# A change to a kernel

A Trainium2 kernel in raw Bass. Each change is traced through the code before it is run; then its result is given, and at the end why.

## The inputs

From the reference program:

~~~python
D_MODEL = 1024
BATCH = 1
SEQ = 256
DEPTH = 2
ATTN_HEADS = 8
HEAD_DIM = 64
ATTN_WIDTH = ATTN_HEADS * HEAD_DIM
CONV_GROUPS = 8
CONV_WIDTH = D_MODEL - ATTN_WIDTH
CONV_KERNEL = 31
MIX_IN = 3 * ATTN_WIDTH + 2 * CONV_WIDTH
ROPE_THETA = 10000.0
MOBA_BLOCK = 256
MOBA_TOPK = 3
MOBA_Q_CHUNK = 32
PEER_HEADS = 8
PEER_NKEYS = 128
PEER_EXPERTS = PEER_NKEYS * PEER_NKEYS
PEER_QDIM = 256
PEER_HALF = PEER_QDIM // 2
PEER_TOPK = 16
PEER_TOK_CHUNK = 128
DEEPNORM_ALPHA = (2 * DEPTH) ** 0.25
DEEPNORM_BETA = (8 * DEPTH) ** -0.25
LN_EPS = 1e-5
kernel_name = "hymba_moba_conformer_peer_deepnorm"
_drawn_inputs = setup_inputs
def setup_inputs(seed: int = 0) -> dict:
    key = jax.random.key(seed)
    ks = jax.random.split(key, 16)
    f32 = jnp.float32
    x = jax.random.normal(ks[0], (BATCH, SEQ, D_MODEL), f32)
    col_scale = jnp.concatenate([
        jnp.ones((2 * ATTN_WIDTH,), f32),
        jnp.full((ATTN_WIDTH,), DEEPNORM_BETA, f32),
        jnp.ones((2 * CONV_WIDTH,), f32)])
    w_in = jax.random.normal(ks[1], (DEPTH, D_MODEL, MIX_IN), f32) * D_MODEL ** -0.5 * col_scale
    conv_w = jax.random.normal(ks[2], (DEPTH, CONV_KERNEL, CONV_WIDTH), f32) * CONV_KERNEL ** -0.5
    conv_b = 0.01 * jax.random.normal(ks[3], (DEPTH, CONV_WIDTH), f32)
    conv_ln_g = 1.0 + 0.01 * jax.random.normal(ks[4], (DEPTH, CONV_WIDTH), f32)
    conv_ln_b = 0.01 * jax.random.normal(ks[5], (DEPTH, CONV_WIDTH), f32)
    w_out = jax.random.normal(ks[6], (DEPTH, D_MODEL, D_MODEL), f32) * D_MODEL ** -0.5 * DEEPNORM_BETA
    ln1_g = 1.0 + 0.01 * jax.random.normal(ks[7], (DEPTH, D_MODEL), f32)
    ln1_b = 0.01 * jax.random.normal(ks[8], (DEPTH, D_MODEL), f32)
    peer_wq = jax.random.normal(ks[9], (DEPTH, D_MODEL, PEER_HEADS * PEER_QDIM), f32) * D_MODEL ** -0.5
    peer_keys = jax.random.normal(ks[10], (DEPTH, PEER_HEADS, 2, PEER_NKEYS, PEER_HALF), f32) * PEER_HALF ** -0.5
    peer_u = jax.random.normal(ks[11], (DEPTH, PEER_EXPERTS, D_MODEL), f32) * D_MODEL ** -0.5
    peer_v = jax.random.normal(ks[12], (DEPTH, PEER_EXPERTS, D_MODEL), f32) * DEEPNORM_BETA
    ln2_g = 1.0 + 0.01 * jax.random.normal(ks[13], (DEPTH, D_MODEL), f32)
    ln2_b = 0.01 * jax.random.normal(ks[14], (DEPTH, D_MODEL), f32)
    return {"x": x, "w_in": w_in, "conv_w": conv_w, "conv_b": conv_b,
            "conv_ln_g": conv_ln_g, "conv_ln_b": conv_ln_b, "w_out": w_out,
            "ln1_g": ln1_g, "ln1_b": ln1_b, "peer_wq": peer_wq, "peer_keys": peer_keys,
            "peer_u": peer_u, "peer_v": peer_v, "ln2_g": ln2_g, "ln2_b": ln2_b}
def setup_inputs(seed=0):
    import zlib
    import numpy as np
    out = dict(_drawn_inputs(seed))
    spreads = {}
    factors = {'conv_b': 2.841, 'conv_ln_g': 3.419, 'conv_ln_b': 3.476}
    for name, (base, spread) in spreads.items():
        noise = np.random.default_rng([zlib.crc32(name.encode()), seed]).standard_normal(out[name].shape)
        drawn = base * np.exp(spread * noise) if base else spread * noise
        out[name] = __import__('jax').numpy.asarray(drawn.astype(out[name].dtype))
    for name, factor in factors.items():
        out[name] = (out[name] * factor).astype(out[name].dtype)
    return out
~~~

## The kernel

This version passes the check below. Parts that the changes do not touch are left out, as marked.

~~~python
from contextlib import ExitStack
import numpy as np
import concourse.bass as bass
from concourse import mybir
P = 128
SEQ, D, DEPTH = 256, 1024, 2
HEADS, DH = 8, 64
AW = HEADS * DH
CW = D - AW
TAPS = 31
PH, NK, TOPK = 8, 128, 16
HC = 2 * PH
# ... lines 13 to 18 left out
KC = D // P
CT = CW // P
PAIRS = HEADS // 2
HALF = D // 2
AG0 = 0
QKV0 = AG0 + 2 * CT
WO0 = QKV0 + 3 * (KC // 2)
WQ0 = WO0 + KC
U0 = WQ0 + HC
V0 = U0 + NK
TILES = V0 + NK
RING = 4
HI_LEAD, LO_LEAD = 3, 2
WHI_LEAD, WLO_LEAD = 2, 1
GROUP = 8
GROUPS = SEQ // GROUP
GROUP_TILES = NK // 2 // GROUPS
TURN_GROUPS = RING // GROUP_TILES
PE_SHARE = 8
DVE_TAPS = ((0, 0, 3, 2, 4, 3, 4, 3), (9, 9, 9, 8, 8, 5, 9, 9))
PE_TAPS = (5, 5, 5, 5, 5, 5, 5, 4)
assert sum(map(sum, DVE_TAPS)) == 3 * TAPS - PE_SHARE and sum(PE_TAPS) == TAPS + PE_SHARE
PROBS_RING = 4
TURNS = NK // RING
LAST = TURNS - 1
# ... lines 44 to 50 stand in the diff
C_RESTS = (1, 0, 1)
PARTS = 3
SEG = NK // 2
WIDE, NARROW = 4, 4
WIDE_SUMS = WIDE * TOPK
SUMS = WIDE_SUMS + (TOPK - WIDE) * NARROW
assert (WIDE + 1) * (NARROW + 1) > TOPK
DVE_STEPS = 505
class Signal:
    def __init__(self, ctx, nc, name, per_layer, unit=1, primed=0):
        self.sem = ctx.enter_context(nc.semaphore(name))
        self.per_layer, self.unit, self.primed = per_layer, unit, primed
        self.one = (self.sem, unit)
    def __call__(self, layer, k):
        return self.sem, (layer * self.per_layer + k + self.primed) * self.unit
class Steps:
    def __init__(self, engine, sem, base, per_turn):
        self.engine, self.sem, self.per_turn = engine, sem, per_turn
        self.base, self.n = base, 0
    def __call__(self, instruction):
        instruction.then_inc(self.sem, 1)
        self.n += 1
        return self.n
    def settle(self, n=None):
        self.engine.wait_ge(self.sem, self.base + (self.n if n is None else n))
    def settle_alone(self, held):
        self.settle()
        self.engine.sem_inc(held, 1)
    def turn(self, i, per_turn):
        return Steps(self.engine, self.sem, self.base + self.n + i * per_turn, per_turn)
# ... lines 81 to 83 left out
def build(nc, x_in, stream, keys_t, conv_p, ln_p, rope, causal, x1_dram, out):
# ... lines 85 to 88 left out
    ds = bass.ds
    ctx = ExitStack()
    with ctx:
# ... lines 92 to 100 left out
        hi = place("hi", [P, RING, D], f32r)
        lo = place("lo", [P, RING, D], f32r)
# ... lines 103 to 114 left out
        xt = place("xt", [P, KC, 2, SEQ], f32r)
# ... lines 116 to 120 left out
        h = place("h", [P, NK * SEQ])
        assert used[0] <= nc.sbuf_top, used[0]
        h_blocks = h[:, :].rearrange("p (b t) -> p b t", t=SEQ)
        def inside(name, at, shape, dt=f32):
            assert at + int(np.prod(shape[1:])) * 4 <= NK * SEQ * 4
# ... lines 126 to 147 left out
        mixed = inside("mixed", 104448, [P, KC, 2, SEQ], f32r)
        res = inside("residual", 120832, [P, TT, D])
        qp_t = inside("peer_q_t", 19968, [P, HC, SEQ])
        keys_sb = inside("keys_sb", 67584, [P, HC, NK])
        s_at = (NK * 3 // 4) * SEQ * 4
        s_sb = inside("scores", s_at, [P, TT * HC * NK])
        t0 = s_at + TT * HC * NK * 4
        top_iu = inside("top_index_u", t0 + 2048, [P, TT, HC, TOPK], u32)
        sg_rest = inside("topk_rest", t0 + 4096, [P, TT, TOP_GROUPS, NK])
# ... lines 157 to 180 left out
        bank = [ctx.enter_context(nc.psum_tensor(f"bank{n}", [P, 512], f32)) for n in range(8)]
        acc_banks = bank[0:4]
        ring_banks = bank[4:8]
# ... lines 184 to 187 left out
        def signal(name, per_layer, unit=1, primed=0):
            return Signal(ctx, nc, name, per_layer, unit, primed)
# ... lines 190 to 192 left out
        tile_used = signal("tile_used", TILES, primed=RING)
# ... lines 194 to 196 left out
        x_ready = signal("x_ready", 2 * TT, primed=2 * TT)
        xt_used = signal("first_chunks_used", 1)
# ... lines 199 to 216 left out
        var_ps, var_done = signal("conv_var_ps", 1), signal("conv_var_done", 1)
        std_done, normed = signal("conv_std_done", 1), signal("conv_normed", CT)
        silu_done = signal("silu_done", CT)
        ln_var, ln_root = signal("ln_var", 2 * TT), signal("ln_root", 2 * TT)
        x1_ready = signal("x1_ready", 2 * TT)
        x1_kept, x1_back = signal("x1_in_dram", TT, 16), signal("x1_back", TT, 16)
        diags_made, conv_ps = signal("tap_diagonals_made", TAPS + PE_SHARE), signal("conv_ps", 2)
        conv_out = signal("conv_ps_out", 2)
        qp_done, sp_ps = signal("peer_q_done", HC), signal("peer_scores_ps", TT * 4)
        s_done = signal("peer_scores_done", TT * 4)
# ... lines 227 to 238 stand in the diff
        dve_steps = ctx.enter_context(nc.semaphore("dve_steps"))
        block = ctx.enter_context(nc.Block())
        @block.sync
        def _(sp):
            def load(turn, rows, j):
                sp.wait_ge(*lo_done[j](0, turn))
                sp.dma_start(raw[:, j, :], stream[ds((RING * rows + j) * P, P), :])\
                  .then_inc(*raw_in[j].one)
            sp.dma_start(raw[:, 0, :], stream[0:P, :]).then_inc(*raw_in[0].one)
            for t in range(TT):
# ... lines 249 to 253 left out
            for layer in range(DEPTH):
                first = layer * turns
                with sp.Fori(first + 1, first + attn) as turn:
                    for j in range(RING):
                        load(turn, turn, j)
                for turn, rows in ((attn, conv), (conv, attn)):
                    for j in range(RING):
                        load(first + turn, first + rows, j)
                with sp.Fori(first + conv + 1, first + turns + (layer + 1 < DEPTH)) as turn:
# ... lines 263 to 272 left out
        def _(pool):
# ... lines 274 to 283 left out
              .then_inc(*consts_made.one)
            with pool.Fori(0, DEPTH) as layer:
                def w_rest(i, j):
                    pool.wait_ge(*whi_done(layer, RING * i + (j + 1)))
                    nc.gpsimd.tensor_tensor(
                        ws[:, j, 1, :], h[:, ds(i * (RING * SEQ) + j * SEQ, SEQ)],
                        ws[:, j, 0, :].bitcast(f32), ALU.subtract).then_inc(*wlo_done.one)
                with pool.Fori(0, TURNS) as i:
                    for j in range(RING):
                        w_rest(i, j)
# ... lines 294 to 301 stand in the diff
                    act.wait_ge(*raw_in[j](layer, turn + 1))
                    act.wait_ge(*tile_used(layer, RING * turn + (j - RING + 1)))
                    nc.scalar.activation(hi[:, j, :], raw[:, j, :], ACT.Copy).then_inc(*hi_done.one)
                def x_heads(done):
                    for c in range(4):
                        act.wait_ge(*xt_ps(layer, done + c + 1))
                        nc.scalar.activation(
                            xt[:, 2 * c:2 * c + 2, 0, :],
                            ring_banks[c][:, :].rearrange("p (k t) -> p k t", k=2), ACT.Copy)\
                          .then_inc(*xt_hi.one)
# ... lines 312 to 319 left out
                act.dma_start(conv_sb[:, :, :], conv_p[ds(layer * P, P), :])\
                   .then_inc(*conv_in.one)
                act.dma_start(rope_sb[:, :, :, :], rope).then_inc(*params_in.one)
                act.dma_start(ln1_g[:, :], ln_p[ds(layer * 4, 1), :].to_broadcast([P, D]))\
                   .then_inc(*params_in.one)
                act.dma_start(ln1_b[:, :], ln_p[ds(layer * 4 + 1, 1), :].to_broadcast([P, D]))\
                   .then_inc(*params_in.one)
                def qk_transposed(c):
                    act.wait_ge(*qk_ps(layer, c + 1))
                    nc.scalar.activation((q_t, k_t)[c // 2][:, 2 * (c % 2):2 * (c % 2) + 2, :],
                                         acc_banks[c][:, :]
                                         .rearrange("p (k t) -> p k t", k=2),
                                         ACT.Copy).then_inc(*qk_done.one)
                diagonals = ([(diag2, 2, tap) for tap in range(PE_SHARE)]
                             + [(diag, 3, tap) for tap in range(TAPS)])
                for n in range(AG0, QKV0):
                    head(0, n + HI_LEAD)
                    c = (n - AG0) // 2
                    if (n - AG0) % 2:
                        act.wait_ge(*tile_used(layer, n + 1))
# ... lines 340 to 343 left out
                    for dst, c, tap in diagonals[6 * (n - AG0 - 1):6 * (n - AG0)] if n > AG0 else ():
                        nc.scalar.activation(dst[:, tap, :], ident[:, :], ACT.Copy,
# ... lines 346 to 352 left out
                for m in range(KC):
# ... lines 354 to 356 left out
                    if m == KC - 1:
# ... lines 358 to 361 left out
                def probs_transposed(g):
                    act.wait_ge(*pt_ps(layer, g + 1))
                    nc.scalar.activation(p_t[:, g % PROBS_RING, :], pt_bank[:, 0:3 * P], ACT.Copy)\
                      .then_inc(*pt_done.one)
                def pv_heads(pair):
                    act.wait_ge(*pv_ps(layer, pair + 1))
                    nc.scalar.activation(mixed[:, pair, 0, :], pv_bank[:, 0:SEQ], ACT.Copy)\
                      .then_inc(*mix_hi.one)
                def exps(g):
                    act.wait_ge(*max_done(layer, g + 1))
                    slot = g % PROBS_RING
                    for t, (c0, c1) in enumerate(((0, P), (P, 3 * P))):
                        nc.scalar.activation(pr[:, slot, c0:c1], score_banks[g % 2][:, c0:c1],
# ... lines 375 to 389 left out
                for c in range(CT):
# ... lines 391 to 396 left out
                    nc.scalar.activation(mixed[:, PAIRS + c, 0, :], sq[:, c, :], ACT.Copy)\
# ... lines 398 to 400 left out
                act.wait_ge(*tile_used(layer, WO0))
                for t in range(TT):
                    nc.scalar.activation(v_sb[:, t, :], bank[4 + t][:, :], ACT.Copy)\
# ... lines 404 to 415 left out
                act.dma_start(keys_sb[:, :, :], keys_t[ds(layer * P, P), :]).then_inc(*keys_in.one)
# ... lines 417 to 427 left out
                def score_group(c):
                    for t in range(TT):
                        act.wait_ge(*sp_ps(layer, TT * c + t + 1))
                        at = (t * HC + c * TOP_GROUPS) * NK
                        nc.scalar.activation(s_sb[:, at:at + TOP_GROUPS * NK],
                                             ring_banks[(TT * c + t) % 4][:, :], ACT.Copy)\
                          .then_inc(*s_done.one)
                for n in range(WQ0, U0):
                    head(0, n + HI_LEAD)
                    act.wait_ge(*tile_used(layer, n + 1))
                    nc.scalar.activation(qp_t[:, n - WQ0, :], acc_banks[(n - WQ0) % 4][:, 0:SEQ],
                                         ACT.Copy).then_inc(*qp_done.one)
# ... lines 440 to 446 stand in the diff
                            after_first()
# ... lines 448 to 457 stand in the diff
                nc.scalar.activation(gate[:, :, :, :], gate[:, :, :, :], ACT.Exp)\
                  .then_inc(*gate_exp.one)
                nc.scalar.preload_act_table(ACT.Gelu)
                with act.Fori(EXP_TURN, G_TURN) as i:
                    u_turn(i)
                act.wait_ge(*tables(layer, TT))
                with act.Fori(G_TURN, LAST) as i:
                    u_turn(i)
                def w_head(i, j):
                    i, j = i + j // RING, j % RING
                    act.wait_ge(*tile_used(layer, RING * i + (V0 + j - RING + 1)))
                    nc.scalar.activation(ws[:, j, 0, :], h[:, ds(i * (RING * SEQ) + j * SEQ, SEQ)],
                                         ACT.Copy).then_inc(*whi_done.one)
                def first_w_heads():
                    act.wait_ge(*w_done(layer, GROUPS))
                    act.wait_ge(*xt_used(layer, 1))
                    for b in range(WHI_LEAD):
# ... lines 475 to 480 stand in the diff
                        w_head(i, j + WHI_LEAD)
                with act.Fori(0, G_TURN - 1) as i:
                    v_turn(i)
                for j in range(RING):
                    head(G_TURN - 1 + V0 // RING, j + HI_LEAD)
                    if j + WHI_LEAD == RING:
                        act.wait_ge(*w_done(layer, 2 * GROUPS))
                    w_head(G_TURN - 1, j + WHI_LEAD)
                act.wait_ge(*x1_kept(layer, TT))
# ... lines 490 to 492 left out
                act.dma_start(ln2_g[:, :], ln_p[ds(layer * 4 + 2, 1), :].to_broadcast([P, D]))\
                   .then_inc(*ln2_in.one)
                act.dma_start(ln2_b[:, :], ln_p[ds(layer * 4 + 3, 1), :].to_broadcast([P, D]))\
                   .then_inc(*ln2_in.one)
                with act.Fori(G_TURN, LAST) as i:
                    v_turn(i)
                for j in range(RING):
                    if j + HI_LEAD < RING:
                        head(LAST + V0 // RING, j + HI_LEAD)
                    if j + WHI_LEAD < RING:
                        w_head(LAST, j + WHI_LEAD)
                nc.scalar.preload_act_table(ACT.Sqrt)
                root(1, 0)
                root(1, 1)
        @block.vector
        def _(dve):
            vec = nc.vector
            dve.wait_ge(*consts_made(0, 1))
            for n, half in enumerate((0, 0, 1, 0, 1)):
                vec.tensor_copy(key_block[:, n], iota[:, half * SEG:(half + 1) * SEG])\
                   .then_inc(*blocks_made.one)
            dve.wait_ge(*blocks_made(0, 5))
            for _ in range(2):
                dve.sem_inc(w_done.sem, 1)
            vec.tensor_copy(ident_b[:, :], ident[:, :]).then_inc(*masks_made.one)
            vec.tensor_copy(tri[:, :], tri_f[:, :]).then_inc(*masks_made.one)
            for t in range(TT):
                dve.wait_ge(*x_loaded[t](0, 1))
                dve.sem_inc(*x_ready.one)
                dve.sem_inc(*x_ready.one)
            with dve.Fori(0, DEPTH) as layer:
                step = Steps(dve, dve_steps, layer * DVE_STEPS, DVE_STEPS)
                def rest(turn, j):
                    turn, j = turn + j // RING, j % RING
# ... lines 527 to 532 stand in the diff
                        vec.tensor_tensor(xt[:, 2 * c:2 * c + 2, 1, :],
                                          ring_banks[c][:, :].rearrange("p (k t) -> p k t", k=2),
                                          xt[:, 2 * c:2 * c + 2, 0, :].bitcast(f32),
                                          ALU.subtract).then_inc(*xt_lo.one)
                def layer_norm(which, gain, shift, last):
                    for t in range(TT):
                        halves = [slice(c * HALF, (c + 1) * HALF) for c in range(2)]
                        if t < TT - 1:
                            dve.wait_ge(*first_summed(layer, which + 1))
                        else:
                            dve.wait_ge(*tile_used(layer, (WQ0, TILES)[which]))
                        summed = [step(vec.scalar_tensor_tensor(
                            res[:, t, cols], x[:, t, cols], ALPHA, acc_banks[2 * t + c][:, :],
                            ALU.mult, ALU.add)) for c, cols in enumerate(halves)]
# ... lines 547 to 563 left out
                        for c, cols in enumerate(halves):
                            vec.scalar_tensor_tensor(
                                x[:, t, cols], res[:, t, cols], ln_rstd[:, t:t + 1],
                                shift[:, cols], ALU.mult, ALU.add).then_inc(*last.one)
                step(vec.memset(u_pad[:, :, 0:TAPS - 1], 0.0))
                rest(0, AG0)
                x_rests(0)
                rest(0, AG0 + 1)
                tap, tap_step, tapped = [0, 0, PE_SHARE], [0, 0, 0], [0]
                def taps(count, chunks):
                    for _ in range(count):
# ... lines 575 to 579 left out
                        if n == 0:
                            tap_step[c] = step(vec.tensor_scalar(
                                acc[:, c, :], window, weight, conv_sb[:, c, TAPS:TAPS + 1],
                                ALU.mult, ALU.add))
                        else:
# ... lines 585 to 588 left out
                            tap_step[c] = step(vec.scalar_tensor_tensor(
                                acc[:, c, :], window, weight, acc[:, c, :], ALU.mult, ALU.add))
                        tap[c], tapped[0] = n + 1, c
                def rotate(banks, dst, before):
                    for t in range(TT):
# ... lines 594 to 608 left out
                        vec.tensor_tensor(dst[:, t, :], m1[:, :], m2[:, :], ALU.add)\
                           .then_inc(*rotated.one)
                for m, count in enumerate(DVE_TAPS[0]):
                    rest(0, AG0 + m + LO_LEAD)
# ... lines 613 to 616 left out
                    if m % 2:
# ... lines 618 to 621 left out
                        dve.sem_inc(*conv_u.one)
                for m, count in enumerate(DVE_TAPS[1]):
                    rest(0, QKV0 + m + LO_LEAD)
                    taps(count, 2 if m < 2 else 3)
                    if m == 5:
                        dve.wait_ge(*params_in(layer, 3))
                        dve.wait_ge(*tile_used(layer, QKV0 + 4))
                        rotate(bank[0:2], q_sb, 0)
                step.settle()
                dve.sem_inc(*acc_done.one)
# ... lines 632 to 639 left out
                def normalise(g):
# ... lines 641 to 643 left out
                    here = pr[:, g % PROBS_RING]
                    step(vec.tensor_scalar(here[:, 0:P], here[:, 0:P],
                                           row_inv[:, 2 * g:2 * g + 1], None, ALU.mult))
                    vec.tensor_scalar(here[:, P:3 * P], here[:, P:3 * P],
# ... lines 648 to 659 left out
                dve.wait_ge(*tile_used(layer, QKV0 + KC))
# ... lines 661 to 665 left out
                rest(0, WO0 - 2)
                dve.wait_ge(*var_ps(layer, 1))
                vec.tensor_scalar(rstd[:, 1, :], var_bank[:, 0:SEQ], EPS, None, ALU.add)\
# ... lines 669 to 675 left out
                rest(0, WO0 - 1)
# ... lines 677 to 680 left out
                rest(0, WO0)
# ... lines 682 to 684 left out
                for g in range(HEADS):
# ... lines 686 to 691 left out
                    if g < 3:
                        rest(0, WO0 + 1 + g)
                    elif g % 2:
                        rest(0, WO0 + PAIRS + g // 2 - 1)
                pv_rests(PAIRS - 1)
                rest(0, WQ0 - 1)
                layer_norm(0, ln1_g, ln1_b, x1_ready)
                rest(0, WQ0)
                x_rests(4)
                made = [WQ0 + 1]
# ... lines 702 to 707 stand in the diff
                        this = src if r == 0 else spare
                        low = slice(8 * r, 8 * r + 8)
                        for g in range(TOP_GROUPS):
                            step(vec.max(values(g)[:, low], this[:, g, :]))
                        more_rests(rests[2 * r])
                        step.settle_alone(dve_held)
                        for g in range(TOP_GROUPS):
                            if r == 0:
                                step(vec.match_replace(spare[:, g, :], values(g)[:, low],
                                                       this[:, g, :], LOWEST))
# ... lines 718 to 724 left out
                for c in range(SCORE_GROUPS):
                    for t in range(TT):
                        dve.wait_ge(*s_done(layer, TT * c + t + 1))
                        dve.sem_inc(dve_held, 1)
# ... lines 729 to 734 left out
                for i in range(PH // PAIR_HEADS):
                    for e in range(PAIR_HEADS):
                        g0 = 2 * (PAIR_HEADS * i + e)
                        sums = comb[:, TT * e:TT * e + TT, :]
                        for cols, a0, n_a, n_b in ((slice(0, WIDE_SUMS), 0, WIDE, TOPK),
                                                   (slice(WIDE_SUMS, SUMS), WIDE, TOPK - WIDE,
                                                    NARROW)):
                            first = top_v[:, :, g0, a0:a0 + n_a]
                            second = top_v[:, :, g0 + 1, 0:n_b]
                            shape = [P, TT, n_a, n_b]
                            step(vec.tensor_tensor(
                                sums[:, :, cols].rearrange("p t (a b) -> p t a b", b=n_b),
                                first[:, :, :, None].to_broadcast(shape),
                                second[:, :, None, :].to_broadcast(shape), ALU.add))
# ... lines 749 to 775 left out
                step(vec.tensor_scalar(whole(place_f), whole(narrow_f),
                                       float(WIDE - WIDE_SUMS // NARROW), None, ALU.add))
# ... lines 778 to 789 left out
                step(vec.tensor_tensor(whole(row_f), whole(row_f), whole(place_f), ALU.add))
                step.settle()
                step(vec.tensor_tensor(whole(col_f), whole(col_f), whole(narrow_f), ALU.add))
                step.settle_alone(dve_held)
                number = iota[:, 0:TOPK][:, None, None, :].to_broadcast([P, TT, TOPK, TOPK])
                for e in range(PH):
# ... lines 796 to 807 left out
                    for half, dst in enumerate((e1, e2)):
                        step.settle(step.n - 1)
                        step(vec.tensor_reduce(dst[:, :, e, :], hit[:, half], X, ALU.add))
# ... lines 811 to 813 left out
                step(vec.tensor_reduce(gate_sum[:, :, :].rearrange("p t g -> p (t g)"),
                                       gate[:, :, :, :].rearrange("p t g k -> p (t g) k"), X,
                                       ALU.add))
# ... lines 817 to 825 left out
                chosen_at = U0 + RING * CHOSEN_TURN
                assert made[0] <= chosen_at + LO_LEAD, made[0] - U0
                more_rests(chosen_at + LO_LEAD - made[0])
                dve.wait_ge(*x1_kept(layer, TT))
                for t in range(TT):
# ... lines 831 to 838 left out
                    for part in range(PARTS):
                        by_group = left.rearrange("p (g t) -> p g t", t=GROUP)
                        last = vec.tensor_copy(
                            gate_part[:, groups, part, :, :],
                            by_group[:, :, :, None].to_broadcast([P, P // GROUP, GROUP, 2]))
                        if part == PARTS - 1:
                            last.then_inc(*tables.one)
                            break
                        step(last)
                        step.settle()
                        step(vec.tensor_tensor(
                            gate_rest[:, part, :].rearrange("p (g t) -> p g t", t=GROUP), by_group,
                            gate_part[:, groups, part, :, 0], ALU.subtract))
                        step.settle()
                        left = gate_rest[:, part, :]
                    more_rests(RING // TT)
                    if t + 1 < TT:
# ... lines 856 to 864 stand in the diff
                def one_hots(seg, i, k):
                    tok = ds(i * (TURN_GROUPS * GROUP) + k * GROUP, GROUP)
                    shape = [P, GROUP, 3, SEG // 2, 2]
                    vec.tensor_tensor(
                        one_hot[:, :, :].rearrange("p t (n k e) -> p t n k e", n=3, e=2),
                        key_block[:, 2 * seg:2 * seg + 3].rearrange("p n (k e) -> p n k e", e=2)
                        [:, None, :, :, :].to_broadcast(shape),
                        i_t[:, tok][:, :, :, None, :].to_broadcast(shape),
                        ALU.is_equal).then_inc(*hot_done.one)
                def gated(seg, i, k):
                    dve.wait_ge(*hot_done(layer, seg * GROUPS + TURN_GROUPS * i + (k + 1)))
                    vec.tensor_tensor(
                        gated_a[:, :, :, :].rearrange("p n t (k e) -> p n t k e", e=2),
                        one_hot[:, :, 0:SEG].rearrange("p t (k e) -> p t k e", e=2)
                        [:, None, :, :, :].to_broadcast(pairs),
                        gate_part[:, ds(i * TURN_GROUPS + k, 1)]
                        .rearrange("p g n t e -> p (g n) t e")
                        [:, :, :, None, :].to_broadcast(pairs),
                        ALU.mult).then_inc(*gated_done.one)
                def gate_block(seg, i, k):
                    dve.wait_ge(*g_ps(layer, seg * GROUPS + TURN_GROUPS * i + (k + 1)))
                    here = h_blocks[:, seg * SEG:(seg + 1) * SEG,
                                    ds(i * (TURN_GROUPS * GROUP) + k * GROUP, GROUP)]
# ... lines 888 to 901 stand in the diff
                gated(0, 0, 0)
# ... lines 903 to 915 stand in the diff
                for j in range(RING - LO_LEAD):
                    rest(LAST + V0 // RING, j + LO_LEAD)
                dve.wait_ge(*x1_back(layer, TT))
                dve.wait_ge(*ln2_in(layer, 2))
                layer_norm(1, ln2_g, ln2_b, x_ready)
                assert step.n == DVE_STEPS, step.n
        @block.tensor
        def _(pe):
            mm = nc.tensor.matmul
            for _ in range(RING):
                pe.sem_inc(tile_used.sem, 1)
            pe.wait_ge(*consts_made(0, 1))
            with pe.Fori(0, DEPTH) as layer:
                def transpose_x(ready, before):
                    for t in range(TT):
                        for c in range(4):
                            if c % 2 == 0:
                                pe.wait_ge(*ready(layer, 2 * t + c // 2 + 1 - before))
                            for k in range(2):
                                last = nc.tensor.transpose(
                                    ring_banks[c][:, k * SEQ + t * P:k * SEQ + (t + 1) * P],
# ... lines 937 to 943 stand in the diff
                        w_hi, w_lo = hi[:, slot, k * P:(k + 1) * P], lo[:, slot, k * P:(k + 1) * P]
# ... lines 945 to 952 stand in the diff
                        dst, cols = banks[c][:, :], slice(col, col + HALF)
                        begin = first and n < len(banks)
                        end = final and n >= len(chunks) - len(banks)
                        mm(dst, stationary(0, t, k), hi[:, slot, cols], start=begin, stop=False)
                        mm(dst, stationary(0, t, k), lo[:, slot, cols], start=False, stop=False)
                        last = mm(dst, stationary(1, t, k), hi[:, slot, cols], start=False,
                                  stop=end)
                    return last
                def by_tile(slot, stationary, chunks, banks, first, final):
                    for t in range(TT):
                        last = tokens_by_tile(t, slot, stationary, chunks, banks[t], first, final)
                    last.then_inc(*tile_used.one)
                def last_tiles(wait, stationary):
                    for t in range(TT):
                        for j in range(RING):
                            if t == 0:
                                wait(j)
                            last = tokens_by_tile(
# ... lines 971 to 973 left out
                            if t == TT - 1:
                                last.then_inc(*tile_used.one)
                        if t == 0:
                            last.then_inc(*first_summed.one)
                def x_part(part, t, k):
                    return xt[:, k, part, t * P:(t + 1) * P]
# ... lines 980 to 983 left out
                def qk_transposed(c):
                    src = (q_sb, k_sb)[c // 2]
                    pe.wait_ge(*rotated(layer, 2 if c < 2 else 4))
                    for k in range(2):
                        pair = 2 * (c % 2) + k
                        for t in range(TT):
                            last = nc.tensor.transpose(
                                acc_banks[c][:, k * SEQ + t * P:k * SEQ + (t + 1) * P],
                                src[:, t, pair * P:(pair + 1) * P], ident[:, :])
                    last.then_inc(*qk_ps.one)
                def conv_pair(c):
                    for e in range(2):
                        n = AG0 + 2 * c + e
                        pe.wait_ge(*lo_done[n % RING](layer, n // RING + 1))
                        tile_by_x(n % RING, ag_banks[c][e][:, 0:SEQ],
                                  xt_before=0 if n == AG0 else None)
# ... lines 1000 to 1004 left out
                def conv_taps(count):
                    for c, tap, weights, n in conv_work[tapped[0]:tapped[0] + count]:
                        last = mm(conv_banks[c][:, 0:SEQ], weights[:, tap, :],
                                  u_pad[:, c, tap:tap + SEQ], start=tap == 0, stop=tap == n - 1)
                        if tap == n - 1:
                            last.then_inc(*conv_ps.one)
# ... lines 1011 to 1016 left out
                for m in range(KC):
# ... lines 1018 to 1024 left out
                    if m == KC - 2:
                        qk_transposed(0)
                        qk_transposed(1)
                def scores(g):
                    if g >= 2:
                        pe.wait_ge(*exp_done(layer, 2 * (g - 1)))
                    dst = score_banks[g % 2]
                    rows = slice(DH * (g % 2), DH * (g % 2) + DH)
                    mm(dst[:, 0:P], ident_b[:, :], tri[:, :], start=True, stop=False)
                    mm(dst[:, 0:P], q_t[rows, g // 2, 0:P], k_t[rows, g // 2, 0:P],
                       start=False, stop=True)
                    mm(dst[:, P:3 * P], q_t[rows, g // 2, P:2 * P], k_t[rows, g // 2, :],
                       start=True, stop=False)
                    mm(dst[:, 2 * P:3 * P], ident_b[:, :], tri[:, :], start=False, stop=True)\
                      .then_inc(*sc_ps.one)
                def probs_transposed(g):
# ... lines 1041 to 1043 left out
                    for c in range(3):
                        last = nc.tensor.transpose(pt_bank[:, c * P:(c + 1) * P],
                                                   pr[:, g % PROBS_RING, c * P:(c + 1) * P],
                                                   ident[:, :])
                    last.then_inc(*pt_ps.one)
                def weighted_values(pair):
                    if pair:
                        pe.wait_ge(*mix_lo(layer, pair))
                    for e in range(2):
# ... lines 1053 to 1055 left out
                        mm(pv_bank[rows, 0:SEQ], v_sb[:, 0, cols],
                           p_t[:, g % PROBS_RING, 0:2 * P], start=True, stop=False)
                        last = mm(pv_bank[rows, P:SEQ], v_sb[:, 1, cols],
                                  p_t[:, g % PROBS_RING, 2 * P:3 * P], start=False, stop=True)
                    last.then_inc(*pv_ps.one)
                def conv_project(c, t):
# ... lines 1062 to 1064 left out
                    last = tokens_by_tile(t, n % RING, mixed_part,
                                          [(PAIRS + c, 0, 0), (PAIRS + c, HALF, 1)],
                                          model_banks[t], c == 0, False)
                    if t == TT - 1:
                        last.then_inc(*tile_used.one)
# ... lines 1070 to 1073 left out
                for c in range(CT):
                    last = mm(mean_bank[:, 0:SEQ], ones[:, :], acc[:, c, :], start=c == 0,
                              stop=c == CT - 1)
                last.then_inc(*mean_ps.one)
# ... lines 1078 to 1081 left out
                for c in range(CT):
                    last = mm(var_bank[:, 0:SEQ], ones[:, :], sq[:, c, :], start=c == 0,
                              stop=c == CT - 1)
                last.then_inc(*var_ps.one)
# ... lines 1086 to 1106 left out
                def key_scores(c):
                    pe.wait_ge(*qp_done(layer, TOP_GROUPS * (c + 1)))
                    pe.wait_ge(*keys_in(layer, 1))
                    for t in range(TT):
                        if c >= 2:
                            pe.wait_ge(*s_done(layer, TT * (c - 2) + t + 1))
                        for k in range(TOP_GROUPS):
                            g = TOP_GROUPS * c + k
                            last = mm(ring_banks[(TT * c + t) % 4][:, k * NK:(k + 1) * NK],
                                      qp_t[:, g, t * P:(t + 1) * P], keys_sb[:, g, :],
                                      start=True, stop=True)
                        last.then_inc(*sp_ps.one)
                transpose_x(x1_ready, 0)
                for n in range(WQ0, U0):
                    pe.wait_ge(*lo_done[n % RING](layer, n // RING + 1))
                    if n >= WQ0 + 4:
                        pe.wait_ge(*qp_done(layer, n - WQ0 - 3))
                    tile_by_x(n % RING, acc_banks[(n - WQ0) % 4][:, 0:SEQ],
                              xt_before=4 if n == WQ0 else None)
                    if n > WQ0 and (n - WQ0) % TOP_GROUPS == 0:
# ... lines 1127 to 1134 stand in the diff
                    for t in range(GROUP):
                        dst = (acc_banks, ring_banks)[seg][k % 2][:, t * SEG:(t + 1) * SEG]
                        for part in range(PARTS):
                            last = mm(dst, one_hot[:, t, SEG:], gated_a[:, part, t, :],
                                      start=part == 0, stop=part == PARTS - 1)
                    last.then_inc(*g_ps.one)
                for j in range(RING):
                    pe.wait_ge(*s_done(layer, TT * (SCORE_GROUPS - 2) + j + 1))
                    u_tile(0, j)
                    if j == 0:
                        key_scores(SCORE_GROUPS - 1)
                with pe.Fori(1, CHOSEN_TURN) as i:
# ... lines 1147 to 1149 left out
                for t in range(TT):
                    for c, src in enumerate((e1, e2, gate)):
                        last = nc.tensor.transpose(
                            bank[t][:, c * P:(c + 1) * P],
                            src[:, t].rearrange("p g k -> p (g k)"), ident[:, :])
                    last.then_inc(*chosen_ps.one)
                with pe.Fori(CHOSEN_TURN, G_TURN) as i:
                    for j in range(RING):
                        u_tile(i, j)
                with pe.Fori(0, TURNS - G_TURN - 1) as i:
                    for j in range(RING):
                        if j % GROUP_TILES == 0:
                            gate_matrices(0, i, j // GROUP_TILES)
                        u_tile(i + G_TURN, j)
                for j in range(RING):
                    if j % GROUP_TILES == 0:
                        gate_matrices(0, TURNS - G_TURN - 1, j // GROUP_TILES)
                    u_tile(LAST, j, j == RING - 1)
                def v_part(j):
                    return lambda part, t, k: ws[:, j, part, t * P:(t + 1) * P]
                def v_turn(i, first=False, gates=False):
                    for j in range(RING):
                        if gates and j % GROUP_TILES == 0:
                            gate_matrices(1, i, j // GROUP_TILES)
                        v_ready(i, j)
                        by_tile(j, v_part(j), [(0, 0, 0), (0, HALF, 1)], model_banks,
                                first and j == 0, False)
# ... lines 1177 to 1183 stand in the diff
                with pe.Fori(G_TURN, LAST) as i:
                    v_turn(i)
                last_tiles(lambda j: v_ready(LAST, j), lambda part, t, j: v_part(j)(part, t, 0))
def rope_table():
    inv = np.power(np.float32(10000.0), -np.arange(0, DH, 2, dtype=np.float32) / DH)
    ang = np.arange(SEQ, dtype=np.float32)[:, None] * inv[None, :].astype(np.float32)
    cos, sin = np.cos(ang), np.sin(ang)
    both = np.stack([np.concatenate([cos, cos], 1), np.concatenate([-sin, sin], 1)], 1)
    return both.reshape(TT, P, 2, DH).transpose(1, 0, 2, 3).astype(np.float32)
def causal_table():
    tri = np.where(np.arange(P)[None, :] <= np.arange(P)[:, None], 0.0, MASKED)
    return np.concatenate([tri, np.zeros((P, P)), tri], 1).astype(np.float32)
def kernel(x, w_in, conv_w, conv_b, conv_ln_g, conv_ln_b, w_out, ln1_g, ln1_b,
# ... lines 1197 to 1201 left out
    ag = w_in[:, :, 3 * AW:].reshape(L, KC, P, 2, CT, P).transpose(0, 4, 3, 2, 1, 5)
    qkv = w_in[:, :, :3 * AW].reshape(L, KC // 2, 2, P, 3, AW).transpose(0, 4, 1, 3, 2, 5)
    wq = peer_wq.reshape(L, KC, P, HC, P).transpose(0, 3, 2, 1, 4)
    u = peer_u.reshape(L, NK, NK, KC, P).transpose(0, 1, 4, 3, 2)
# ... lines 1206 to 1208 left out
    keys_t = np.asarray(peer_keys).transpose(0, 4, 1, 2, 3).reshape(L * P, HC * NK)
# ... lines 1210 to 1226 left out
~~~

## The check

Each version is built for the chip and then run in the instruction-level simulator with its race detector on. The run must end, and the outputs must be finite and agree with the reference within bounds. A version can fail by a data race, a semaphore race, a deadlock, NaN or inf, wrong values, a read of memory that it has not written, or a refusal by the build. The simulator fills memory that was never written with NaN and refuses most reads of bytes that still belong to an earlier tile.

## Change 1, to the kernel above

~~~diff
--- before.py
+++ after.py
@@ -44,7 +44,8 @@
 TOP_GROUPS = 4
 SCORE_GROUPS = HC // TOP_GROUPS
 PAIR_HEADS = 2
-EXP_TURN, CHOSEN_TURN = 8, 11
+EXP_TURN, CHOSEN_TURN = 9, 13
+ADD_LAG, GELU_LAG = RING, RING - 1
 G_TURN = TURNS // 2
 A_RESTS = ((1, 0, 1, 0),) * 6 + ((1, 1, 1, 0),) * 2
 B_RESTS = (0, 1, 1, 0)
@@ -227,12 +228,14 @@
         best_done, gate_exp = signal("best_done", 1), signal("gate_exp", 1)
         chosen, chosen_ps = signal("chosen", 1), signal("chosen_t_ps", TT)
         tables = signal("chosen_tables", TT)
-        gelu_done = signal("gelu_done", NK, primed=RING)
+        u_half, u_added = signal("u_half_kept", NK), signal("u_added", NK, primed=RING)
+        gelu_done = signal("gelu_done", NK)
         hot_done, gated_done = signal("onehots_done", 2 * GROUPS), signal("gated_done", 2 * GROUPS)
         blocks_made = signal("key_blocks_made", 5)
         g_ps, w_done = signal("gate_matrix_ps", 2 * GROUPS), signal("w_done", 2 * GROUPS, primed=2)
         whi_done, wlo_done = signal("w_hi_done", NK), signal("w_lo_done", NK)
         out_done = signal("out_done", 1, 16)
+        act_held = ctx.enter_context(nc.semaphore("act_held"))
         pe_held = ctx.enter_context(nc.semaphore("pe_held"))
         dve_held = ctx.enter_context(nc.semaphore("dve_held"))
         pool_held = ctx.enter_context(nc.semaphore("pool_held"))
@@ -294,8 +297,6 @@
         @block.scalar
         def _(act):
             act.wait_ge(*consts_made(0, 1))
-            for _ in range(RING):
-                act.sem_inc(gelu_done.sem, 1)
             with act.Fori(0, DEPTH) as layer:
                 def head(turn, j):
                     turn, j = turn + j // RING, j % RING
@@ -440,7 +441,14 @@
                     if n > WQ0 and (n - WQ0) % TOP_GROUPS == 0:
                         score_group((n - WQ0) // TOP_GROUPS - 1)
                 nc.scalar.preload_act_table(ACT.Gelu)
-                def u_turn(i, before_last=None, after_first=None):
+                def u_block(i, j):
+                    return h[:, ds(i * (RING * SEQ) + j * SEQ, SEQ)]
+                def gelu(i, j):
+                    act.wait_ge(*u_added(layer, RING * i + (j + 1)))
+                    act.sem_inc(act_held, 1)
+                    nc.scalar.activation(u_block(i, j), u_block(i, j), ACT.Gelu)\
+                      .then_inc(*gelu_done.one)
+                def u_turn(i, before_last=None, after_first=None, first=False):
                     for j in range(RING):
                         head(i + U0 // RING, j + HI_LEAD)
                         if after_first and j == 1:
@@ -448,10 +456,11 @@
                         if before_last and j == RING - 1:
                             before_last()
                         act.wait_ge(*tile_used(layer, RING * i + (U0 + j + 1)))
-                        nc.scalar.activation(h[:, ds(i * (RING * SEQ) + j * SEQ, SEQ)],
-                                             ring_banks[j][:, 0:SEQ], ACT.Gelu)\
-                          .then_inc(*gelu_done.one)
-                u_turn(0, after_first=lambda: score_group(SCORE_GROUPS - 1))
+                        nc.scalar.activation(u_block(i, j), ring_banks[j][:, SEQ:2 * SEQ],
+                                             ACT.Copy).then_inc(*u_half.one)
+                        if not first or j >= GELU_LAG:
+                            gelu(i, j - GELU_LAG)
+                u_turn(0, after_first=lambda: score_group(SCORE_GROUPS - 1), first=True)
                 with act.Fori(1, EXP_TURN) as i:
                     u_turn(i)
                 act.wait_ge(*best_done(layer, 1))
@@ -475,6 +484,8 @@
                         nc.scalar.activation(ws[:, b, 0, :], h[:, b * SEQ:(b + 1) * SEQ],
                                              ACT.Copy).then_inc(*whi_done.one)
                 u_turn(LAST, first_w_heads)
+                for j in range(RING - GELU_LAG, RING):
+                    gelu(LAST, j)
                 def v_turn(i):
                     for j in range(RING):
                         head(i + V0 // RING, j + HI_LEAD)
@@ -527,6 +538,11 @@
                     dve.wait_ge(*hi_done(layer, RING * turn + (j + 1)))
                     vec.tensor_tensor(lo[:, j, :], raw[:, j, :], hi[:, j, :].bitcast(f32),
                                       ALU.subtract).then_inc(*lo_done[j].one)
+                def add_halves(i, j):
+                    dve.wait_ge(*u_half(layer, RING * i + (j + 1)))
+                    here = h[:, ds(i * (RING * SEQ) + j * SEQ, SEQ)]
+                    vec.tensor_tensor(here, ring_banks[j][:, 0:SEQ], here, ALU.add)\
+                       .then_inc(*u_added.one)
                 def x_rests(done):
                     for c in range(4):
                         dve.wait_ge(*xt_hi(layer, done + c + 1))
@@ -702,6 +718,8 @@
                 def more_rests(count):
                     for n in range(made[0], made[0] + count):
                         rest(0, n)
+                        if n - ADD_LAG >= U0:
+                            add_halves((n - ADD_LAG - U0) // RING, n % RING)
                     made[0] += count
                 def top16(values, index, src, spare, rests):
                     for r in range(2):
@@ -856,9 +874,13 @@
                         dve.wait_ge(*tables(layer, t + 1))
                 dve.wait_ge(*tables(layer, TT))
                 dve.sem_inc(dve_held, 1)
+                def u_rest(i, j):
+                    rest(i + U0 // RING, j + LO_LEAD)
+                    add_halves(i + (j + LO_LEAD) // RING - ADD_LAG // RING,
+                               (j + LO_LEAD) % RING)
                 def u_rests(i):
                     for j in range(RING):
-                        rest(i + U0 // RING, j + LO_LEAD)
+                        u_rest(i, j)
                 with dve.Fori(CHOSEN_TURN + 1, G_TURN) as i:
                     u_rests(i)
                 pairs = [P, 3, GROUP, SEG // 2, 2]
@@ -888,14 +910,17 @@
                     src = (acc_banks, ring_banks)[seg][k % 2][:, :]
                     vec.tensor_tensor(here, src.rearrange("p (t b) -> p b t", b=SEG), here,
                                       ALU.mult).then_inc(*w_done.one)
-                def gate_turn(seg, i, first_tile, following):
+                def gate_turn(seg, i, following):
                     for k in range(TURN_GROUPS):
                         gate_block(seg, i, k)
                         after = (seg, i, k + 1) if k + 1 < TURN_GROUPS else following
                         if after:
                             one_hots(*after)
                         for j in range(GROUP_TILES):
-                            rest(i + first_tile // RING, GROUP_TILES * k + j + LO_LEAD)
+                            if seg == 0:
+                                u_rest(i + G_TURN, GROUP_TILES * k + j)
+                            else:
+                                rest(i + V0 // RING, GROUP_TILES * k + j + LO_LEAD)
                             if after and j == 0:
                                 gated(*after)
                 one_hots(0, 0, 0)
@@ -903,13 +928,15 @@
                 dve.wait_ge(*gelu_done(layer, SEG))
                 dve.sem_inc(dve_held, 1)
                 with dve.Fori(0, G_TURN - 1) as i:
-                    gate_turn(0, i, U0 + NK // 2, (0, i + 1, 0))
-                gate_turn(0, G_TURN - 1, U0 + NK // 2, (1, 0, 0))
+                    gate_turn(0, i, (0, i + 1, 0))
+                gate_turn(0, G_TURN - 1, (1, 0, 0))
+                for j in range(LO_LEAD, RING):
+                    add_halves(LAST, j)
                 dve.wait_ge(*gelu_done(layer, NK))
                 dve.sem_inc(dve_held, 1)
                 with dve.Fori(0, G_TURN - 1) as i:
-                    gate_turn(1, i, V0, (1, i + 1, 0))
-                gate_turn(1, G_TURN - 1, V0, None)
+                    gate_turn(1, i, (1, i + 1, 0))
+                gate_turn(1, G_TURN - 1, None)
                 with dve.Fori(G_TURN, LAST) as i:
                     for j in range(RING):
                         rest(i + V0 // RING, j + LO_LEAD)
@@ -937,7 +964,7 @@
                                     x[:, t, (2 * c + k) * P:(2 * c + k + 1) * P], ident[:, :])
                             if t == TT - 1:
                                 last.then_inc(*xt_ps.one)
-                def tile_by_x(slot, dst, last_of_x=False, xt_before=None):
+                def tile_by_x(slot, dst, xt_before=None):
                     for k in range(KC):
                         if xt_before is not None and k % 2 == 0:
                             pe.wait_ge(*xt_lo(layer, xt_before + k // 2 + 1))
@@ -945,8 +972,6 @@
                         mm(dst, w_hi, xt[:, k, 0, :], start=k == 0, stop=False)
                         mm(dst, w_hi, xt[:, k, 1, :], start=False, stop=False)
                         last = mm(dst, w_lo, xt[:, k, 0, :], start=False, stop=k == KC - 1)
-                        if last_of_x and k == WHI_LEAD - 1:
-                            last.then_inc(*xt_used.one)
                     last.then_inc(*tile_used.one)
                 def tokens_by_tile(t, slot, stationary, chunks, banks, first, final):
                     for n, (k, col, c) in enumerate(chunks):
@@ -1127,8 +1152,19 @@
                         key_scores((n - WQ0) // TOP_GROUPS - 1)
                 def u_tile(i, j, last_of_x=False):
                     pe.wait_ge(*lo_done[j](layer, i + (U0 // RING + 1)))
-                    pe.wait_ge(*gelu_done(layer, RING * i + (j - RING + 1)))
-                    tile_by_x(j, ring_banks[j][:, 0:SEQ], last_of_x)
+                    pe.wait_ge(*u_added(layer, RING * i + (j - RING + 1)))
+                    dst = ring_banks[j]
+                    for k in range(KC):
+                        w_hi, w_lo = hi[:, j, k * P:(k + 1) * P], lo[:, j, k * P:(k + 1) * P]
+                        both = xt[:, k, :, :].rearrange("p s t -> p (s t)")
+                        if k:
+                            mm(dst[:, 0:SEQ], w_lo, xt[:, k, 0, :], start=False, stop=False)
+                        last = mm(dst[:, :], w_hi, both, start=k == 0, stop=k == KC - 1)
+                        if k == 0:
+                            last = mm(dst[:, 0:SEQ], w_lo, xt[:, k, 0, :], start=False, stop=False)
+                        if last_of_x and k == WHI_LEAD - 1:
+                            last.then_inc(*xt_used.one)
+                    last.then_inc(*tile_used.one)
                 def gate_matrices(seg, i, k):
                     pe.wait_ge(*gated_done(layer, seg * GROUPS + TURN_GROUPS * i + (k + 1)))
                     pe.wait_ge(*w_done(layer, seg * GROUPS + TURN_GROUPS * i + (k - 1)))
@@ -1177,7 +1213,7 @@
                 def v_ready(i, j):
                     pe.wait_ge(*lo_done[j](layer, i + (V0 // RING + 1)))
                     pe.wait_ge(*wlo_done(layer, RING * i + (j + 1)))
-                pe.wait_ge(*gelu_done(layer, NK - 2))
+                pe.wait_ge(*u_added(layer, NK - 2))
                 v_turn(0, first=True, gates=True)
                 with pe.Fori(1, G_TURN) as i:
                     v_turn(i, gates=True)
~~~

### Trace

1. The diff, in order.
   - Constants: `EXP_TURN, CHOSEN_TURN` become 9 and 13; `ADD_LAG` = 4 and `GELU_LAG` = 3 are new.
   - Semaphores: `u_half`, `u_added` (declared `primed=RING`) and `act_held` are new; `gelu_done` loses `primed=RING`.
   - ACT start: the four `act.sem_inc(gelu_done.sem, 1)` go.
   - ACT u phase: `u_turn` copies bank columns 256:512 to `h`, increments `u_half`, then runs `gelu` three blocks late, waiting on `u_added`. Three trailing gelus follow `u_turn(LAST, ...)`.
   - DVE: `add_halves` adds columns 0:256 of `ring_banks[j]` to the block in `h` and increments `u_added`. It is called from `more_rests`, `u_rest` and a tail of two.
   - DVE: `gate_turn` loses `first_tile` and chooses `u_rest` or `rest` by `seg`.
   - PE: `tile_by_x` loses `last_of_x`; `u_tile` streams both x halves at once and waits on `u_added`; the wait before `v_turn(0, ...)` also moves to `u_added`.

2. Constants by hand. `QKV0` = 8, `WO0` = 8 + 12 = 20, `WQ0` = 28, `U0` = 44, `V0` = 172. `GROUPS` = 32, `GROUP_TILES` = 2, `TURN_GROUPS` = 2, `TURNS` = 32, `G_TURN` = 16, `LAST` = 31. `U0 % 4` is 0, so `n % RING` in `more_rests` names the same slot as block `n - 4 - U0`.

3. Is the new accumulation sound? At k = 0, `mm(dst[:, :], w_hi, both, start=k == 0, ...)` opens all 512 columns, and w_lo then adds to 0:256. For k = 1 to 7, w_lo comes first and the wide matmul last, with `stop` at k = 7. The output is 512 fp32, exactly one 2 KiB bank. Columns 0:256 hold hi·x_hi + lo·x_hi and columns 256:512 hold hi·x_lo. Their sum gives the same three products as before. `start=True` occurs once, so no bit is cleared midway.

4. Are the operands legal? `both` joins s and t of `xt[:, k, :, :]`, which are contiguous: 2·256 = 512 moving columns, the limit the Trainium skill's TensorE page gives. `add_halves` takes one PSUM and one SBUF input on VectorE and writes fp32 to SBUF. The ACT copy reads PSUM. All are permitted.

5. Do ACT and DVE collide on one ring bank? The ACT copy waits for `tile_used`. DVE's read waits for `u_half`, which that copy increments on completion. The next PE write of the slot waits for `u_added` of the block four earlier. Bank access is therefore PE, ACT, DVE, PE, each step joined by a semaphore.

6. Who supplies the first `u_added` values? `Signal.__call__` returns `(layer * per_layer + k + primed) * unit`. In layer 0, `u_tile(0, 0)` runs `pe.wait_ge(*u_added(layer, RING * i + (j - RING + 1)))`, so k = -3 and the awaited value is -3 + 4 = 1. Slots 1, 2 and 3 await 2, 3 and 4.

7. `Signal.__init__` only stores `primed`; it increments nothing. Other primed signals get explicit increments: `pe.sem_inc(tile_used.sem, 1)` four times, `dve.sem_inc(w_done.sem, 1)` twice, and `x_ready.one` twice per t. `gelu_done` had its own loop on ACT, which the diff removes. The diff adds no `sem_inc` on `u_added.sem`. The name is new, so no unchanged line left out of the listing can name it. Its only increment is in `add_halves`.

8. Can `add_halves` supply value 1 before PE needs it? It begins `dve.wait_ge(*u_half(layer, RING * i + (j + 1)))`, which for block 0 means `u_half` >= 1. That comes from the ACT copy in `u_turn(0, ...)`, which first runs `act.wait_ge(*tile_used(layer, RING * i + (U0 + j + 1)))`, the use of stream tile 44. That use is the end of `u_tile(0, 0)`, which is standing at `u_added` >= 1. The cycle is PE → DVE add → ACT copy → PE. It closes in layer 0 at the first u tile.

9. Does anything earlier break that cycle? DVE's first add comes at n = 48 in `more_rests`. No add precedes a u tile, and `rest(0, n)` never increments `u_added`. The cycle holds on every schedule.

10. Apart from priming, do the lags agree where DVE waits for `gelu_done(layer, SEG)`, value 64? `more_rests` reaches `made[0]` = 44 + 52 + 2 = 98, then adds two rests for each of two t, ending at 102. Its last n is 101, giving block 53, so 54 adds.

11. `dve.Fori(CHOSEN_TURN + 1, G_TURN)` runs i = 14 and 15. At i = 14, the four `u_rest` calls add (13,2), (13,3), (14,0), (14,1). At i = 15 they add (14,2), (14,3), (15,0), (15,1). The total is 54 + 8 = 62, blocks 0 to 61.

12. After `one_hots(0, 0, 0)` and `gated(0, 0, 0)`, DVE stands at `gelu_done` >= 64. Gelu of block 62 waits for `u_added(layer, 63)`. Blocks 62 and 63 are added only by `u_rest(16, 0)` and `u_rest(16, 1)` inside `gate_turn(0, 0, ...)`, which comes after that wait. This is a second cycle, DVE → ACT gelu → DVE, and priming would not cure it.

13. The end of the u phase. `u_rest(31, 3)` adds (31,1), and the tail `for j in range(LO_LEAD, RING)` adds (31,2) and (31,3). That makes 128 before `gelu_done(layer, NK)`, so the lag is closed there, unlike at block 64.

14. PE before the v phase waits for `u_added(layer, NK - 2)`, value 130 with priming, meaning blocks 0 to 125 added. Seg 1 gate matrices alternate `ring_banks[0]` and `ring_banks[1]`, whose last blocks are 124 and 125. The wait covers both.

15. `xt_used` still fires at k = 1, on the wide matmul, which is the last reader of chunk 1 in that tile. ACT's `first_w_heads` waits on it. The placement of `ws` is left out, so the overlay is not judged.

16. Weighing. The build has no evident objection in the printed lines, and nothing altered runs before the u phase except the removed priming. The first fault met should be PE stuck at `u_added` >= 1 with the semaphore at 0, certain on every schedule. The wait for 64 gelus with only 62 adds stands behind it as a second certain stop. The forecast is a deadlock in layer 0 at the first u tile.

Verdict before the run: it deadlocks (chance of passing: 2 in 100).

### Result

The version deadlocked.

~~~text
DeadlockException: Deadlock detected!
simulate(): machine quiescent with 38 timeline(s) still parked — deadlock:
  core 0 I-1004: parked on SemWait { wait: SyncWait { sync_type: semaphore, id: 109, ant_name: Some("tile_used"), wait_mode: sem_ge_reg, wait_value: None, wait_reg: Some("Activation_tmp_1001") }, receive_overhead_ns: 8 }
  core 0 I-3050: parked on SemWait { wait: SyncWait { sync_type: semaphore, id: 161, ant_name: Some("peer_scores_done"), wait_mode: sem_ge_reg, wait_value: None, wait_reg: Some("DVE_tmp_2649") }, receive_overhead_ns: 11 }
  core 0 I-5827: parked on SemWait { wait: SyncWait { sync_type: semaphore, id: 168, ant_name: Some("u_added"), wait_mode: sem_ge_reg, wait_value: None, wait_reg: Some("PE_tmp_5824") }, receive_overhead_ns: 29 }
~~~

## Trying a fix

Steps 6 to 9 found this: PE's I-5827 is parked on `u_added`, ACT's I-1004 on `tile_used`, DVE's I-3050 on `peer_scores_done`. A repair must supply four DVE increments. Step 12's stop at 64 needs mending too, in both the add lag and `GELU_LAG`.

~~~diff
--- before.py
+++ after.py
@@ -470,6 +470,9 @@
                 with act.Fori(EXP_TURN, G_TURN) as i:
                     u_turn(i)
+                for j in range(RING - GELU_LAG, RING):
+                    gelu(G_TURN - 1, j)
                 act.wait_ge(*tables(layer, TT))
-                with act.Fori(G_TURN, LAST) as i:
+                u_turn(G_TURN, first=True)
+                with act.Fori(G_TURN + 1, LAST) as i:
                     u_turn(i)
                 def w_head(i, j):
@@ -526,4 +529,6 @@
             for _ in range(2):
                 dve.sem_inc(w_done.sem, 1)
+            for _ in range(RING):
+                dve.sem_inc(u_added.sem, 1)
             vec.tensor_copy(ident_b[:, :], ident[:, :]).then_inc(*masks_made.one)
             vec.tensor_copy(tri[:, :], tri_f[:, :]).then_inc(*masks_made.one)
@@ -919,5 +924,6 @@
                         for j in range(GROUP_TILES):
                             if seg == 0:
-                                u_rest(i + G_TURN, GROUP_TILES * k + j)
+                                rest(i + G_TURN + U0 // RING, GROUP_TILES * k + j + LO_LEAD)
+                                add_halves(i + G_TURN, GROUP_TILES * k + j)
                             else:
                                 rest(i + V0 // RING, GROUP_TILES * k + j + LO_LEAD)
@@ -926,4 +932,6 @@
                 one_hots(0, 0, 0)
                 gated(0, 0, 0)
+                for j in range(LO_LEAD, RING):
+                    add_halves(G_TURN - 1, j)
                 dve.wait_ge(*gelu_done(layer, SEG))
                 dve.sem_inc(dve_held, 1)
@@ -931,6 +939,4 @@
                     gate_turn(0, i, (0, i + 1, 0))
                 gate_turn(0, G_TURN - 1, (1, 0, 0))
-                for j in range(LO_LEAD, RING):
-                    add_halves(LAST, j)
                 dve.wait_ge(*gelu_done(layer, NK))
                 dve.sem_inc(dve_held, 1)
~~~

Four increments admit the first u tiles. Adds of blocks 62 and 63, and gelus of 61 to 63, now precede the wait for 64; later each block is added once, two rests behind, ending at 127 without the tail, and gelu restarts at 64. The printed orders close no cycle. The left-out rests around `best_done` and `gate_exp`, and scratch under `h` with `EXP_TURN` 9 and `CHOSEN_TURN` 13, remain the main risks, moderate together. Chance of passing: 73 in 100.

The patched version passed the check.

The pass confirms that the patched version clears both the missing priming and the stop at 64 in the simulator; it was not run on a chip. It cures both faults, though no run tested the ACT hunk or the DVE hunks alone. PE's wait does not ask that DVE make the four start-up increments, as the try says; the patch puts them on the engine that also makes the later ones. It gives up part of the lag: in the `seg == 0` gate turns each add follows two rests behind, not four. Running the adds at `LO_LEAD` throughout is another place to mend the add side.

## Why change 1 failed

The deciding rule comes from the code: a wait counted with `primed` needs that many real increments on its own semaphore from work that does not itself stand behind that wait. Before the change ACT's loop on `gelu_done` supplied them for the semaphore on which PE waited. A chip would hang too: the Trainium skill's hang-debugging page names unsatisfiable semaphore waits as a cause.

The second rule is that a wait for a phase's total needs every counted completion to be reachable without work that stands behind that wait. Before the change `gelu_done` counted activations that needed no DVE add. With the lags, ACT's gelu of block 63 stood behind its copy of block 66, whose `rest` DVE issues only after the wait for 64. So the adds of blocks 62 and 63 and the gelu of block 63 had to move. The gelus of blocks 61 and 62 stood behind the copies of blocks 64 and 65, whose rests DVE issues before the wait, so they could have stayed; the patch moves all three together.

The trace in hindsight. Steps 6 to 8 decided the first stop, and they hold. The message shows DVE further back than the `u_half` wait of step 8: it is parked on `peer_scores_done`, because ACT copies the last score group in `u_turn(0, ...)` at j = 1, behind the `tile_used` wait at j = 0 on which ACT is parked. It is the same stop, since DVE's first add comes later still.

The second cycle, of steps 10 to 12, is real by the code, but no run shows it, since the first stop hides it. In the patched version `add_halves(G_TURN - 1, j)` supplies blocks 62 and 63 before the wait, `add_halves(i + G_TURN, GROUP_TILES * k + j)` goes on from block 64, so that none is added twice, and `gelu(G_TURN - 1, j)` issues the last three gelus in time.

The trace missed that last leg: ACT's gelu of block 63 stood inside turn `G_TURN`, behind the copy of block 66, so the adds alone would not cure it.

The failing run says nothing of steps 13 to 15. The passing run bears on steps 14 and 15, whose lines the patch left alone; the tail of step 13 is gone, because the adds in the gate turns now end at block 127.

To carry over. When a slot-free wait moves to a new primed semaphore, find the start-up increments on that semaphore itself. When a stage is made to lag, count its completions at each mid-phase total wait, on every engine in the chain.
